# A change to a kernel

A Trainium2 kernel in Tile. Each change is traced through the code before it is run; then its result is given, and at the end why.

## The reference

~~~python
import math
import jax, jax.numpy as jnp
from jax import lax
import numpy as np
D_MODEL = 1024
BATCH = 1
SEQ = 512
DEPTH = 1
N_HEADS = 8
HEAD_DIM = D_MODEL // (2 * N_HEADS)
V_DIM = 2 * HEAD_DIM
ATT_QK_WIDTH = N_HEADS * 2 * HEAD_DIM
ATT_V_WIDTH = N_HEADS * V_DIM
ROPE_DIM = HEAD_DIM // 4
ROPE_THETA = 500000.0
Q_BLOCK = 128
POOL_WINDOWS = (2, 4, 8, 16)
N_POOL_GROUPS = 4
POOL_GROUP_IN = 128
POOL_WIDTH = N_POOL_GROUPS * POOL_GROUP_IN
POOL_GROUP_OUT = D_MODEL // N_POOL_GROUPS
N_BRANCHES = 2
D_FF = 4 * D_MODEL
IN_WIDTH = 2 * ATT_QK_WIDTH + ATT_V_WIDTH + POOL_WIDTH + N_BRANCHES * D_MODEL
RMS_EPS = 1e-6
kernel_name = "hybrid_diffattn_pool_gated_block"
def lambda_init(layer_idx):
    return 0.8 - 0.6 * math.exp(-0.3 * layer_idx)
def rmsnorm(x, g):
    xf = x.astype(jnp.float32)
    y = xf * lax.rsqrt(jnp.mean(xf * xf, axis=-1, keepdims=True) + RMS_EPS)
    return (y * g.astype(jnp.float32)).astype(x.dtype)
def rope_partial(t, cos, sin):
    half = ROPE_DIM // 2
    t1 = t[..., :half]
    t2 = t[..., half:ROPE_DIM]
    rest = t[..., ROPE_DIM:]
    return jnp.concatenate([t1 * cos - t2 * sin, t2 * cos + t1 * sin, rest], axis=-1)
def diff_attention(q, k, v, positions, lam, subln_g, lam_init):
    B, S = q.shape[0], q.shape[1]
    inv_freq = ROPE_THETA ** (-jnp.arange(0, ROPE_DIM, 2, dtype=jnp.float32) / ROPE_DIM)
    ang = positions.astype(jnp.float32)[..., None] * inv_freq
    cos = jnp.cos(ang)[:, :, None, :].astype(q.dtype)
    sin = jnp.sin(ang)[:, :, None, :].astype(q.dtype)
    q = rope_partial(q.reshape(B, S, N_HEADS * 2, HEAD_DIM), cos, sin).reshape(B, S, N_HEADS, 2, HEAD_DIM)
    k = rope_partial(k.reshape(B, S, N_HEADS * 2, HEAD_DIM), cos, sin).reshape(B, S, N_HEADS, 2, HEAD_DIM)
    q = q * (HEAD_DIM ** -0.5)
    outs = []
    for i in range(S // Q_BLOCK):
        q0 = i * Q_BLOCK
        kend = q0 + Q_BLOCK
        qb = q[:, q0:kend]
        kb = k[:, :kend]
        vb = v[:, :kend]
        s = jnp.einsum('bqhcd,bkhcd->bhcqk', qb, kb).astype(jnp.float32)
        mask = jnp.arange(kend)[None, :] <= (q0 + jnp.arange(Q_BLOCK))[:, None]
        s = jnp.where(mask, s, -jnp.inf)
        p = jax.nn.softmax(s, axis=-1)
        w = p[:, :, 0] - lam * p[:, :, 1]
        outs.append(jnp.einsum('bhqk,bkhd->bqhd', w.astype(v.dtype), vb))
    o = jnp.concatenate(outs, axis=1)
    o = rmsnorm(o, subln_g) * (1.0 - lam_init)
    return o.reshape(B, S, ATT_V_WIDTH)
def multiscale_pool(u, w_pool, pool_scale):
    B, S = u.shape[0], u.shape[1]
    uf = u.astype(jnp.float32).reshape(B, S, N_POOL_GROUPS, POOL_GROUP_IN)
    c = lax.cumsum(uf, axis=1)
    idx = jnp.arange(S)
    parts = []
    for g, w in enumerate(POOL_WINDOWS):
        cg = c[:, :, g]
        c_prev = jnp.pad(cg, ((0, 0), (w, 0), (0, 0)))[:, :S]
        cnt = jnp.minimum(idx + 1, w).astype(jnp.float32)[None, :, None]
        parts.append((cg - c_prev) / cnt - uf[:, :, g])
    d = jnp.stack(parts, axis=2).astype(u.dtype)
    y = jnp.einsum('bsgc,gcd->bsgd', d, w_pool).reshape(B, S, D_MODEL)
    return y * pool_scale
def setup_inputs(seed: int = 0) -> dict:
    key = jax.random.key(seed)
    ks = jax.random.split(key, 18)
    f32 = jnp.float32
    x = jax.random.normal(ks[0], (BATCH, SEQ, D_MODEL), f32)
    offs = jax.random.randint(ks[1], (BATCH, 1), 0, 1024, dtype=jnp.int32)
    positions = (offs + jnp.arange(SEQ, dtype=jnp.int32)[None, :]).astype(jnp.int32)
    gain = lambda k, n: 1.0 + 0.02 * jax.random.normal(k, (DEPTH, n), f32)
    return {
        "x": x,
        "positions": positions,
        "norm_attn_g": gain(ks[2], D_MODEL),
        "w_in": jax.random.normal(ks[3], (DEPTH, D_MODEL, IN_WIDTH), f32) * D_MODEL ** -0.5,
        "lam_q1": 0.1 * jax.random.normal(ks[4], (DEPTH, HEAD_DIM), f32),
        "lam_k1": 0.1 * jax.random.normal(ks[5], (DEPTH, HEAD_DIM), f32),
        "lam_q2": 0.1 * jax.random.normal(ks[6], (DEPTH, HEAD_DIM), f32),
        "lam_k2": 0.1 * jax.random.normal(ks[7], (DEPTH, HEAD_DIM), f32),
        "subln_g": gain(ks[8], V_DIM),
        "w_pool": jax.random.normal(ks[9], (DEPTH, N_POOL_GROUPS, POOL_GROUP_IN, POOL_GROUP_OUT), f32) * POOL_GROUP_IN ** -0.5,
        "pool_scale": 1.0 + 0.1 * jax.random.normal(ks[10], (DEPTH, D_MODEL), f32),
        "w_out": jax.random.normal(ks[11], (DEPTH, D_MODEL, D_MODEL), f32) * D_MODEL ** -0.5,
        "norm_mlp_g": gain(ks[12], D_MODEL),
        "w_up": jax.random.normal(ks[13], (DEPTH, D_MODEL, D_FF), f32) * D_MODEL ** -0.5,
        "w_down": jax.random.normal(ks[14], (DEPTH, D_FF, D_MODEL), f32) * D_FF ** -0.5,
        "final_norm_g": 1.0 + 0.02 * jax.random.normal(ks[15], (D_MODEL,), f32),
    }
def reference(x, positions, norm_attn_g, w_in, lam_q1, lam_k1, lam_q2, lam_k2, subln_g,
              w_pool, pool_scale, w_out, norm_mlp_g, w_up, w_down, final_norm_g):
    B, S = x.shape[0], x.shape[1]
    splits = np.cumsum([ATT_QK_WIDTH, ATT_QK_WIDTH, ATT_V_WIDTH, POOL_WIDTH]).tolist()
    for l in range(DEPTH):
        lam_init = lambda_init(l)
        h = rmsnorm(x, norm_attn_g[l])
        u = h @ w_in[l]
        u_q, u_k, u_v, u_pool, u_gate = jnp.split(u, splits, axis=-1)
        q = u_q.reshape(B, S, N_HEADS, 2, HEAD_DIM)
        k = u_k.reshape(B, S, N_HEADS, 2, HEAD_DIM)
        v = u_v.reshape(B, S, N_HEADS, V_DIM)
        lam = (jnp.exp(jnp.sum(lam_q1[l].astype(jnp.float32) * lam_k1[l].astype(jnp.float32)))
               - jnp.exp(jnp.sum(lam_q2[l].astype(jnp.float32) * lam_k2[l].astype(jnp.float32)))
               + lam_init)
        a = diff_attention(q, k, v, positions, lam, subln_g[l], lam_init)
        p = multiscale_pool(u_pool, w_pool[l], pool_scale[l])
        gates = jax.nn.sigmoid(u_gate.reshape(B, S, N_BRANCHES, D_MODEL))
        merged = gates[:, :, 0] * a + gates[:, :, 1] * p
        x = x + (merged @ w_out[l]).astype(x.dtype)
        h2 = rmsnorm(x, norm_mlp_g[l])
        z = jnp.square(jax.nn.relu(h2 @ w_up[l]))
        x = x + (z @ w_down[l]).astype(x.dtype)
    return rmsnorm(x, final_norm_g)
_drawn_inputs = setup_inputs
def setup_inputs(seed=0):
    import zlib
    import numpy as np
    out = dict(_drawn_inputs(seed))
    spreads = {}
    factors = {'norm_attn_g': 3.165,
     'lam_k1': 4.54,
     'lam_q2': 4.817,
     'subln_g': 18.518,
     'norm_mlp_g': 10.309,
     'final_norm_g': 22.911,
     'pool_scale': 2.833}
    for name, (base, spread) in spreads.items():
        noise = np.random.default_rng([zlib.crc32(name.encode()), seed]).standard_normal(out[name].shape)
        drawn = base * np.exp(spread * noise) if base else spread * noise
        out[name] = __import__('jax').numpy.asarray(drawn.astype(out[name].dtype))
    for name, factor in factors.items():
        out[name] = (out[name] * factor).astype(out[name].dtype)
    return out
~~~

## The kernel

This version passes the check below.

~~~python
import math
from contextlib import ExitStack
import numpy as np
import concourse.bass as bass
import concourse.tile as tile
from concourse import mybir
from concourse._compat import with_exitstack
from concourse.masks import make_identity
F32 = mybir.dt.float32
F32R = mybir.dt.float32r
I32 = mybir.dt.int32
AF = mybir.ActivationFunctionType
ALU = mybir.AluOpType
AX = mybir.AxisListType
P = 128
S = 512
D = 1024
NK = D // P
H = 8
NT = S // P
EPS = 1e-6
NCON = 313
LAM_INIT = 0.8 - 0.6 * math.exp(-0.3 * 0)
WINDOWS = (2, 4, 8, 16)
NEG = -3.0e38
MAGIC = 1.5 * 2.0**23
INV_FREQ = (1.0, 0.1939227432012558, 0.03760603070259094, 0.007292664609849453, 0.0014142135623842478,
            0.00027424818836152554, 5.3182957344688475e-05, 1.0313385246263351e-05)
def _pieces(v, n, bits=11):
    out = []
    for _ in range(n):
        e = math.floor(math.log2(abs(v)))
        q = 2.0 ** (e - bits + 1)
        p = math.floor(v / q) * q
        out.append(p)
        v -= p
    out.append(float(np.float32(v)))
    return out
SWAP = list(range(8, 16)) + list(range(0, 8)) + list(range(16, 32))
LAG = (2, 5, 7, 10, 12, 14, 15, 20)
@with_exitstack
def block_kernel(ctx, tc, xT, x_tok, gains, pos, consts, w_in, w_v, w_pool, w_out, w_up, w_dn, out):
    nc = tc.nc
    V, A, G, T = nc.vector, nc.scalar, nc.gpsimd, nc.tensor
    EXPLN = "natural_log_exp_and_others"
    A.preload_act_table_set(EXPLN)
    def after(later, earlier):
        tc.add_manual_dep(
            later.ins, earlier.ins.name,
            mybir.DependencyInfo(mybir.DependencyClass.NoSync, mybir.DependencyReason.DATA), reason="issue order",
        )
    ctx1 = ExitStack()
    cp = ctx.enter_context(tc.tile_pool(name="cp", bufs=1))
    big = ctx.enter_context(tc.tile_pool(name="big", bufs=1))
    wp = ctx.enter_context(tc.tile_pool(name="wp", bufs=1))
    cf = ctx1.enter_context(tc.tile_pool(name="cf", bufs=1))
    tp = ctx1.enter_context(tc.tile_pool(name="tp", bufs=1))
    ps = ctx.enter_context(tc.tile_pool(name="ps", bufs=1, space=bass.MemoryType.PSUM))
    def bank(i, name):
        return ps.tile([P, S], F32, tag=f"b{i}", name=name)
    class Rot:
        def __init__(self, ids):
            self.ids, self.n = ids, 0
        def __call__(self, name):
            b = bank(self.ids[self.n % len(self.ids)], name)
            self.n += 1
            return b
    def B16(slot, dt, name):
        return big.tile([P, NK, S], dt, tag=f"s{slot}", name=name)
    def tmp(tag, name, shape=(P, S), dt=F32, bufs=2):
        return tp.tile(list(shape), dt, tag=tag, name=name, bufs=bufs)
    def f(ap):
        return ap.bitcast(F32)
    def load_w(src, name, nsplit=1, parts=None):
        raw = wp.tile([P, 1024], F32, tag="wr", name=f"wr_{name}", bufs=3)
        if nsplit == 1:
            nc.sync.dma_start(out=raw, in_=src)
        else:
            w = 1024 // nsplit
            for i in range(nsplit)[parts or slice(None)]:
                nc.sync.dma_start(out=raw[:, i * w : (i + 1) * w], in_=src[:, i * w : (i + 1) * w])
        hi = wp.tile([P, 1024], F32R, tag="wh", name=f"wh_{name}", bufs=4)
        lo = wp.tile([P, 1024], F32R, tag="wl", name=f"wl_{name}", bufs=4)
        return raw, hi, lo
    def split_w(raw, hi, lo, sl=slice(0, 1024), eng=None):
        ins = A.copy(out=hi[:, sl], in_=raw[:, sl])
        (eng or G).tensor_tensor(out=lo[:, sl], in0=raw[:, sl], in1=f(hi)[:, sl], op=ALU.subtract)
        return ins
    def get_w(src, name, eng=None):
        raw, hi, lo = load_w(src, name)
        if eng == "dma":
            A.copy(out=hi, in_=raw)
            A.mul(out=lo, in_=f(hi), mul=-1.0)
            G.dma_start(out=lo, in_=src, accum_op=ALU.add)
        else:
            split_w(raw, hi, lo, eng=eng)
        return hi, lo
    def mm3(acc, hi, lo, rh, rl):
        for k in range(NK):
            c = slice(k * P, (k + 1) * P)
            T.matmul(acc, lhsT=hi[:, c], rhs=rh[:, k, :], start=k == 0, stop=False)
            T.matmul(acc, lhsT=hi[:, c], rhs=rl[:, k, :], start=False, stop=False)
        for k in range(NK):
            c = slice(k * P, (k + 1) * P)
            T.matmul(acc, lhsT=lo[:, c], rhs=rh[:, k, :], start=False, stop=k == NK - 1)
    con = cp.tile([P, NCON], F32, name="con")
    g1c, g2c, gfc, pscc = (con[:, 8 * i : 8 * i + 8] for i in range(4))
    wv0 = load_w(w_v[0, 0], "v0_0", 2, slice(0, 1))
    nc.sync.dma_start(out=g1c, in_=consts[:, 0:8])
    invc = con[:, 32:40]
    rcc = con[:, 40:56]
    lamv = con[:, 56:312].rearrange("p (a d) -> p a d", a=4)
    subc = con[:, 312:313]
    posi = cf.tile([P, NT], I32, name="posi")
    xh = B16(0, F32R, "xh")
    xl = B16(1, F32R, "xl")
    ident = cp.tile([P, P], F32, name="ident")
    make_identity(nc, ident)
    onesr = cp.tile([P, P], F32R, name="onesr")
    ones = f(onesr)
    G.memset(ones, 1.0)
    eps = cp.tile([P, 1], F32, name="eps")
    G.memset(eps, EPS)
    mask = cf.tile([P, S], F32, name="mask")
    G.memset(mask, 0.0)
    G.affine_select(
        out=mask[:, 384:512], in_=mask[:, 384:512], pattern=[[-1, P]],
        compare_op=ALU.is_ge, fill=NEG, base=0, channel_multiplier=1,
    )
    warm = bank(7, "warm")
    for _ in range(8):
        T.matmul(warm[:, :P], lhsT=ones, rhs=ones, start=True, stop=True)
    ssx = tmp("y", "ssx", bufs=1)
    vh = B16(2, F32R, "vh")
    vl = B16(3, F32R, "vl")
    rcol = cf.tile([P, NT, 2], F32, name="rcol")
    rb = cf.tile([P, S], F32, name="rb")
    gt0 = tmp("g", "gx0", (P, 4, S), bufs=1)
    def xprep(k):
        xt = gt0[:, k % 4, :]
        nc.sync.dma_start(out=xt, in_=xT[k])
        A.activation(out=xh[:, k, :], in_=xt, func=AF.Copy, scale=g1c[:, k : k + 1])
        V.scalar_tensor_tensor(
            out=xl[:, k, :], in0=xt, scalar=g1c[:, k : k + 1], in1=f(xh)[:, k, :],
            op0=ALU.mult, op1=ALU.subtract,
        )
    def xsquare(k):
        xt = gt0[:, k % 4, :]
        if k == 0:
            ins = A.activation(out=ssx, in_=xt, func=AF.Square)
        else:
            sq = tmp("sq", f"sq{k}")
            ins = A.activation(out=sq, in_=xt, func=AF.Square)
            G.tensor_tensor(out=ssx, in0=ssx, in1=sq, op=ALU.add)
        return ins
    def rsqrt(dst, src, t, n):
        A.activation(out=dst, in_=src, func=AF.Ln, scale=1.0 / n, bias=eps)
        A.activation(out=dst, in_=dst, func=AF.Exp, scale=-0.5)
        A.activation(out=t, in_=dst, func=AF.Square, scale=1.0 / math.sqrt(n))
        V.scalar_tensor_tensor(out=t, in0=src, scalar=n * EPS, in1=t, op0=ALU.add, op1=ALU.mult)
        V.scalar_tensor_tensor(out=dst, in0=t, scalar=-3.0, in1=dst, op0=ALU.add, op1=ALU.mult)
    for n in range(2):
        accs = [bank(4 * n + t, f"v{n}_{t}") for t in range(NT)]
        for kk in range(4):
            if n == 0:
                xprep(2 * kk)
            if n == 0 and kk == 0:
                raw, hi, lo = wv0
                nc.sync.dma_start(out=raw[:, 512:], in_=w_v[0, 0, :, 512:])
            else:
                raw, hi, lo = load_w(w_v[n, kk], f"v{n}_{kk}", 2 if n == 0 else 1)
            for k2 in range(2):
                if n == 0 and k2 == 1:
                    xprep(2 * kk + 1)
                sl = slice(k2 * 512, k2 * 512 + 512)
                split = split_w(raw, hi, lo, sl, eng=V)
                k = 2 * kk + k2
                for t in range(NT):
                    tsl = slice(t * P, t * P + P)
                    T.matmul(accs[t], lhsT=xh[:, k, tsl], rhs=hi[:, sl], start=k == 0, stop=False)
                    T.matmul(accs[t], lhsT=xh[:, k, tsl], rhs=lo[:, sl], start=False, stop=False)
                    T.matmul(accs[t], lhsT=xl[:, k, tsl], rhs=hi[:, sl], start=False, stop=k == NK - 1)
                if n == 0:
                    after(xsquare(k), split)
        if n == 0:
            pr = bank(4, "pr")
            T.matmul(pr, lhsT=ones, rhs=ssx, start=True, stop=True)
            rsqrt(rb, pr, tmp("sq", "nt1"), D)
            A.mul(out=rb, in_=rb, mul=-0.5)
            pc = bank(5, "pc")
            for t in range(NT):
                T.matmul(pc[:, 2 * t : 2 * t + 2], lhsT=ssx[:, t * P : t * P + P], rhs=ones[:, 0:2], start=True, stop=True)
            rct = cf.tile([P, NT, 2], F32, name="rct")
            rsqrt(rcol, pc[:, 0:8].rearrange("p (a b) -> p a b", a=NT), rct, D)
            A.mul(out=rcol, in_=rcol, mul=-0.5)
        for t in range(NT):
            vd = [v_[:, 4 * n : 4 * n + 4, t * P : t * P + P] for v_ in (vh, f(vh), vl)]
            av = accs[t].rearrange("p (h d) -> p h d", h=4)
            A.activation(out=vd[0], in_=av, func=AF.Copy, scale=rcol[:, t, 0:1])
            V.scalar_tensor_tensor(
                out=vd[2], in0=av, scalar=rcol[:, t, 0:1], in1=vd[1],
                op0=ALU.mult, op1=ALU.subtract,
            )
    nc.sync.dma_start(out=con[:, 8:], in_=consts[:, 8:])
    nc.sync.dma_start(out=posi, in_=pos)
    lpr = tmp("pb", "lpr", (P, 2, 64), bufs=1)
    V.tensor_tensor(out=lpr, in0=lamv[:, 0:2, :], in1=lamv[:, 2:4, :], op=ALU.mult)
    lsum = cf.tile([P, 2], F32, name="lsum")
    V.reduce_sum(out=lsum, in_=lpr, axis=AX.X)
    A.activation(out=lsum, in_=lsum, func=AF.Exp)
    lvec = cf.tile([P, 1], F32, name="lvec")
    V.tensor_tensor(out=lvec, in0=lsum[:, 1:2], in1=lsum[:, 0:1], op=ALU.subtract)
    V.tensor_scalar(out=lvec, in0=lvec, scalar1=-LAM_INIT, scalar2=None, op0=ALU.add)
    V.tensor_scalar(out=subc, in0=subc, scalar1=-0.5 * (1.0 - LAM_INIT), scalar2=None, op0=ALU.mult)
    sh = [P, NT, 8]
    posf = cf.tile([P, NT], F32, name="posf")
    V.tensor_copy(out=posf, in_=posi)
    r_ = cf.tile(sh, F32, name="r_")
    k_ = cf.tile(sh, F32, name="k_")
    kh_ = cf.tile(sh, F32, name="kh_")
    V.tensor_tensor(
        out=r_, in0=posf.rearrange("p (t o) -> p t o", o=1).to_broadcast(sh),
        in1=invc.rearrange("p (o f) -> p o f", o=1).to_broadcast(sh), op=ALU.mult,
    )
    def rnd(dst, src, scale):
        V.tensor_scalar(out=dst, in0=src, scalar1=scale, scalar2=MAGIC, op0=ALU.mult, op1=ALU.add)
        V.tensor_scalar(out=dst, in0=dst, scalar1=-MAGIC, scalar2=None, op0=ALU.add)
    def submul(kk, c):
        V.scalar_tensor_tensor(out=r_, in0=kk, scalar=-c, in1=r_, op0=ALU.mult, op1=ALU.add)
    TP = 2.0 * math.pi
    rnd(k_, r_, 1.0 / (TP * 4096))
    rnd(kh_, k_, 1.0 / 512)
    V.tensor_scalar(out=kh_, in0=kh_, scalar1=512.0, scalar2=None, op0=ALU.mult)
    V.tensor_tensor(out=k_, in0=k_, in1=kh_, op=ALU.subtract)
    for c in _pieces(TP * 4096, 3):
        submul(kh_, c)
        submul(k_, c)
    rnd(k_, r_, 1.0 / TP)
    for c in _pieces(TP, 2):
        submul(k_, c)
    arg = cf.tile([P, 2, NT, 8], F32, name="arg")
    V.tensor_scalar(out=k_, in0=r_, scalar1=-1.0, scalar2=math.pi, op0=ALU.mult, op1=ALU.add)
    V.tensor_tensor(out=kh_, in0=r_, in1=k_, op=ALU.min)
    V.tensor_scalar(out=k_, in0=r_, scalar1=-1.0, scalar2=-math.pi, op0=ALU.mult, op1=ALU.add)
    V.tensor_tensor(out=arg[:, 1], in0=kh_, in1=k_, op=ALU.max)
    V.tensor_scalar(out=k_, in0=r_, scalar1=-1.0, scalar2=None, op0=ALU.mult)
    V.tensor_tensor(out=k_, in0=k_, in1=r_, op=ALU.max)
    V.tensor_scalar(out=arg[:, 0], in0=k_, scalar1=-1.0, scalar2=math.pi / 2, op0=ALU.mult, op1=ALU.add)
    sn = A.activation(out=arg, in_=arg, func=AF.Sin)
    after(A.preload_act_table_set(EXPLN), sn)
    tabs = []
    for i, fill in ((0, 1.0), (1, 0.0)):
        tk = tmp("q1", f"rt{i}", (P, NT, 2, 8, 8))
        G.memset(tk, fill)
        for c in range(2):
            for x_ in range(2):
                sc = -1.0 if (i == 1 and x_ == 0) else 1.0
                V.tensor_scalar(out=tk[:, :, c, x_, :], in0=arg[:, i], scalar1=sc, scalar2=None, op0=ALU.mult)
        pt = bank((0, 1)[i], f"pt{i}")
        for t in range(NT):
            T.transpose(out=pt[:, t * P : t * P + P], in_=tk[:, t].rearrange("p c x f -> p (c x f)"), identity=ident)
        tab = cf.tile([P, S], F32, name=f"tab{i}")
        V.tensor_tensor(out=tab, in0=pt, in1=rb, op=ALU.mult)
        tabs.append(tab)
    cosR, sinR = tabs
    acc = Rot((0, 1, 2))
    sbk = Rot((3, 4))
    tbk = Rot((5, 6))
    obk = Rot((7,))
    mh, ml = vh, vl
    wt_all = big.tile([P, 2, NT, S], F32R, tag="s4", name="wt")
    def rope(acc_, name):
        q1 = tmp("q1", f"q1{name}")
        V.tensor_tensor(out=q1, in0=acc_, in1=cosR, op=ALU.mult)
        sw = tmp("sw", f"sw{name}")
        V.stream_shuffle(out=sw, in_=acc_, mask=SWAP)
        G.tensor_tensor(out=sw, in0=sw, in1=sinR, op=ALU.mult)
        V.tensor_tensor(out=q1, in0=q1, in1=sw, op=ALU.add)
        return q1
    def proj(m, name, eng=None):
        hi, lo = get_w(w_in[m], name, eng)
        a_ = acc(name)
        mm3(a_, hi, lo, xh, xl)
        return a_
    lo_, hi_ = slice(0, 64), slice(64, 128)
    kzs = [cf.tile([P, 2, S], F32R, name=f"kz{i}") for i in range(2)]
    for kz in kzs:
        G.memset(f(kz)[hi_, 0, :], 0.0)
        G.memset(f(kz)[lo_, 1, :], 0.0)
    def qk(h):
        qs = tp.tile([P, 2, S], F32R, tag="qs", name=f"qs{h}", bufs=2)
        ks = tp.tile([P, 2, S], F32R, tag="ks", name=f"ks{h}", bufs=2)
        kz = kzs[h % 2]
        q = rope(proj(h, f"q{h}", V), f"q{h}")
        for c, own, oth in ((0, lo_, hi_), (1, hi_, lo_)):
            A.copy(out=qs[own, c, :], in_=q[own])
            V.tensor_tensor(out=qs[oth, c, :], in0=q[own], in1=f(qs)[own, c, :], op=ALU.subtract)
        k = rope(proj(8 + h, f"k{h}", V), f"k{h}")
        for c, own, oth in ((0, lo_, hi_), (1, hi_, lo_)):
            A.copy(out=kz[own, c, :], in_=k[own])
        for c, own, oth in ((0, lo_, hi_), (1, hi_, lo_)):
            A.copy(out=ks[oth, c, :], in_=f(kz)[own, c, :])
            G.tensor_tensor(out=ks[own, c, :], in0=k[own], in1=f(kz)[own, c, :], op=ALU.subtract)
        return qs, ks, kz
    def attn(h, qs, ks, kz):
        wt = wt_all
        for i in range(NT):
            N = (i + 1) * P
            qsl = slice(i * P, i * P + P)
            pr = tmp(f"p{i}", f"p{h}_{i}", (P, 2, N), bufs=1)
            st = tmp("st", f"st{h}_{i}", (P, 6), bufs=3)
            for c in range(2):
                s_ = sbk(f"s{h}_{i}_{c}")
                T.matmul(s_[:, :N], lhsT=qs[:, c, qsl], rhs=ks[:, c, :N], start=True, stop=False)
                T.matmul(s_[:, :N], lhsT=qs[:, c, qsl], rhs=kz[:, c, :N], start=False, stop=True)
                V.tensor_tensor_reduce(
                    out=pr[:, c, :N], in0=s_[:, :N], in1=mask[:, S - N :], scale=-0.125, scalar=-NEG,
                    op0=ALU.add, op1=ALU.min, accum_out=st[:, c : c + 1],
                )
                A.activation(out=pr[:, c, :N], in_=pr[:, c, :N], func=AF.Exp, scale=-1.0,
                             bias=st[:, c : c + 1], accum_out=st[:, 2 + c : 3 + c])
            V.reciprocal(out=st[:, 4:6], in_=st[:, 2:4])
            V.tensor_scalar(out=st[:, 5:6], in0=st[:, 5:6], scalar1=lvec, scalar2=None, op0=ALU.mult)
            A.activation(out=pr[:, 1, :N], in_=pr[:, 1, :N], func=AF.Copy, scale=st[:, 5:6])
            V.scalar_tensor_tensor(out=pr[:, 0, :N], in0=pr[:, 0, :N], scalar=st[:, 4:5], in1=pr[:, 1, :N],
                                   op0=ALU.mult, op1=ALU.add)
            t_ = tbk(f"t{h}_{i}")
            for j in range(i + 1):
                T.transpose(out=t_[:, j * P : j * P + P], in_=pr[:, 0, j * P : j * P + P], identity=ident)
            tv = t_[:, :N].rearrange("p (j q) -> p j q", q=P)
            A.copy(out=wt[:, 0, : i + 1, qsl], in_=tv)
            V.tensor_tensor(out=wt[:, 1, : i + 1, qsl], in0=tv, in1=f(wt)[:, 0, : i + 1, qsl], op=ALU.subtract)
        o_ = obk(f"o{h}")
        n = 0
        for vv, ww in ((vh, 0), (vl, 0), (vh, 1)):
            for j in range(NT):
                T.matmul(o_[:, j * P :], lhsT=vv[:, h, j * P : j * P + P], rhs=wt[:, ww, j, j * P :], start=n == 0, stop=n == 11,
                         skip_group_check=True)
                n += 1
        o = tmp("o", f"o{h}", bufs=2)
        A.copy(out=o, in_=o_)
        sqh = tmp("sqh", f"sqh{h}", dt=F32R, bufs=1)
        A.activation(out=sqh, in_=o_, func=AF.Square)
        sql = tmp("y", f"sql{h}", dt=F32R, bufs=1)
        sq = tmp("sq", f"sqo{h}")
        (V if h == H - 1 else G).tensor_tensor(out=sq, in0=o, in1=o, op=ALU.mult)
        (V if h == H - 1 else G).tensor_tensor(out=sql, in0=sq, in1=f(sqh), op=ALU.subtract)
        ss = obk(f"ss{h}")
        T.matmul(ss, lhsT=onesr, rhs=sqh, start=True, stop=False)
        T.matmul(ss, lhsT=onesr, rhs=sql, start=False, stop=True)
        y = tmp("y", f"y{h}", bufs=1)
        rsqrt(y, ss, sq, P)
        if h == H - 1:
            return o, y
        V.scalar_tensor_tensor(out=o, in0=o, scalar=subc, in1=y, op0=ALU.mult, op1=ALU.mult)
        return o, None
    def pool(g):
        w = WINDOWS[g]
        a_ = proj(24 + g, f"u{g}", "dma")
        pad = tmp("u", f"u{g}", (P, 16 + S), bufs=1)
        G.memset(pad[:, :16], 0.0)
        u = pad[:, 16:]
        V.tensor_tensor(out=u, in0=a_, in1=rb, op=ALU.mult)
        bufs_ = [tmp("pa", f"pa{g}", (P, 16 + S), bufs=1), tmp("pb", f"pb{g}", (P, 16 + S), bufs=1)]
        for b_ in bufs_[:g]:
            G.memset(b_[:, :16], 0.0)
        cur, s_ = pad, 1
        n = 0
        while s_ < w:
            nxt = bufs_[n % 2]
            G.tensor_tensor(out=nxt[:, 16:], in0=cur[:, 16:], in1=cur[:, 16 - s_ : 16 + S - s_], op=ALU.add)
            cur, s_, n = nxt, 2 * s_, n + 1
        win = cur[:, 16:]
        d = bufs_[n % 2][:, 16:]
        V.scalar_tensor_tensor(out=d, in0=win, scalar=1.0 / w, in1=u, op0=ALU.mult, op1=ALU.subtract)
        V.tensor_tensor(out=d[:, :w], in0=win[:, :w], in1=rcc[:, :w], op=ALU.mult)
        V.tensor_tensor(out=d[:, :w], in0=d[:, :w], in1=u[:, :w], op=ALU.subtract)
        dh = tmp("dh", f"dh{g}", dt=F32R, bufs=1)
        dl = tmp("dl", f"dl{g}", dt=F32R, bufs=1)
        A.copy(out=dh, in_=d)
        V.tensor_tensor(out=dl, in0=d, in1=f(dh), op=ALU.subtract)
        wr = tmp("sq", f"wpr{g}", (P, 256))
        nc.sync.dma_start(out=wr, in_=w_pool[:, g, :])
        wph = wt_all[:, 0, 2, 0:256]
        wpl = wt_all[:, 1, 2, 0:256]
        A.copy(out=wph, in_=wr)
        V.tensor_tensor(out=wpl, in0=wr, in1=f(wph), op=ALU.subtract)
        return dh, dl, wph, wpl
    def gate(m, name, dst):
        a_ = proj(m, name, "dma")
        V.tensor_tensor(out=dst, in0=a_, in1=rb, op=ALU.mult)
    def merge(h, a, sa, sp, dh, dl, wph, wpl):
        a, y = a
        if y is not None:
            V.scalar_tensor_tensor(out=a, in0=a, scalar=subc, in1=sa, op0=ALU.mult, op1=ALU.mult)
            V.tensor_tensor(out=a, in0=a, in1=y, op=ALU.mult)
        else:
            G.tensor_tensor(out=a, in0=a, in1=sa, op=ALU.mult)
        p_ = acc(f"pp{h}")
        c = slice((h % 2) * P, (h % 2) * P + P)
        T.matmul(p_, lhsT=wph[:, c], rhs=dh, start=True, stop=False)
        T.matmul(p_, lhsT=wph[:, c], rhs=dl, start=False, stop=False)
        T.matmul(p_, lhsT=wpl[:, c], rhs=dh, start=False, stop=True)
        V.scalar_tensor_tensor(out=sp, in0=p_, scalar=pscc[:, h : h + 1], in1=sp, op0=ALU.mult, op1=ALU.mult)
        V.tensor_tensor(out=a, in0=a, in1=sp, op=ALU.add)
        A.copy(out=mh[:, h, :], in_=a)
        V.tensor_tensor(out=ml[:, h, :], in0=a, in1=f(mh)[:, h, :], op=ALU.subtract)
    state = {}
    def filler_list():
        for g in range(4):
            def p_(g=g):
                state["gt", g] = tmp("g", f"g{g}", (P, 4, S), bufs=1)
                state["p", g] = pool(g)
            yield p_
            for i in range(4):
                h = 2 * g + i // 2
                def g_(g=g, i=i, h=h):
                    gate((28, 36)[i % 2] + h, ("ga", "gp")[i % 2] + str(h), state["gt", g][:, i])
                    if i == 3:
                        gt = state["gt", g]
                        sg = A.activation(out=gt, in_=gt, func=AF.Sigmoid)
                        after(A.preload_act_table_set(EXPLN), sg)
                yield g_
    fillers = list(filler_list())
    nf = 0
    outs = {}
    cur = qk(0)
    for h in range(H):
        outs[h] = attn(h, *cur)
        cur = qk(h + 1) if h < H - 1 else None
        while nf < LAG[h]:
            fillers[nf]()
            nf += 1
            if nf % 5 == 0:
                g = nf // 5 - 1
                gt = state["gt", g]
                for i in range(2):
                    merge(2 * g + i, outs[2 * g + i], gt[:, 2 * i], gt[:, 2 * i + 1], *state["p", g])
    ctx1.close()
    bk = ctx.enter_context(tc.tile_pool(name="bk", bufs=1, reuse_waits="tile"))
    acc = Rot(tuple(range(8)))
    x1 = big.tile([P, NT, D], F32, tag="s0", name="x1")
    gh = B16(1, F32R, "x1gh")
    gl = B16(4, F32R, "x1gl")
    st = cp.tile([P, NT, 8], F32, name="st2")
    def gain(i):
        g = bk.tile([P, D], F32, tag="gb", name=f"gain{i}", bufs=1)
        nc.sync.dma_start(out=g, in_=gains[i])
        A.mul(out=g, in_=g, mul=-0.5)
        return g
    h2 = bk.tile([P, NT, D], F32, tag="zfl", name="h2", bufs=1)
    def square(t, n, junk):
        A.activation(out=junk, in_=x1[:, t, n * 512 : n * 512 + 512], func=AF.Square, accum_out=st[:, t, n : n + 1])
    def row_early(t, n):
        V.tensor_scalar(out=st[:, t, 2:3], in0=st[:, t, n : n + 1], scalar1=1.0 / D, scalar2=EPS, op0=ALU.mult, op1=ALU.add)
        V.tensor_scalar(out=st[:, t, 3:4], in0=st[:, t, n : n + 1], scalar1=D * EPS, scalar2=None, op0=ALU.add)
    def row_scale(t, n):
        src, r, u = (st[:, t, i : i + 1] for i in (n, 4, 5))
        A.activation(out=r, in_=src, func=AF.Ln, scale=1.0 / D, bias=st[:, t, 2:3])
        A.activation(out=r, in_=r, func=AF.Exp, scale=-0.5)
        A.activation(out=u, in_=r, func=AF.Square, scale=1.0 / math.sqrt(D))
        V.scalar_tensor_tensor(out=u, in0=src, scalar=st[:, t, 3:4], in1=u, op0=ALU.add, op1=ALU.mult)
        V.scalar_tensor_tensor(out=r, in0=u, scalar=-3.0, in1=r, op0=ALU.add, op1=ALU.mult)
        return r
    def mm_rows(a_, t, k, w, start, stop):
        hi, lo = w
        sl, tsl = slice((k % 2) * 512, (k % 2) * 512 + 512), slice(t * P, t * P + P)
        T.matmul(a_, lhsT=mh[:, k, tsl], rhs=hi[:, sl], start=start, stop=False)
        T.matmul(a_, lhsT=mh[:, k, tsl], rhs=lo[:, sl], start=False, stop=False)
        T.matmul(a_, lhsT=ml[:, k, tsl], rhs=hi[:, sl], start=False, stop=stop)
    def x1_add(t, n, a_):
        xs = x1[:, t, n * 512 : n * 512 + 512]
        V.tensor_tensor(out=xs, in0=a_, in1=xs, op=ALU.add)
        square(t, n, h2[:, t, :512])
    po = [acc(f"po0_{t}") for t in range(NT)]
    for kk in range(4):
        w = get_w(w_out[0, kk], f"o0_{kk}", V if kk % 2 else None)
        for k in (2 * kk, 2 * kk + 1):
            for t in range(NT):
                mm_rows(po[t], t, k, w, k == 0, k == NK - 1)
    for t in range(NT):
        nc.sync.dma_start(out=x1[:, t, :], in_=x_tok[t])
    for t in range(NT):
        x1_add(t, 0, po[t])
        row_early(t, 0)
    g2b = gain(0)
    ws = [get_w(w_out[1, kk], f"o1_{kk}", V if kk % 2 else None) for kk in range(4)]
    for t in range(NT):
        a_ = acc(f"po1_{t}")
        for k in range(NK):
            mm_rows(a_, t, k, ws[k // 2], k == 0, k == NK - 1)
        x1_add(t, 1, a_)
        V.scalar_tensor_tensor(out=h2[:, t], in0=x1[:, t, :], scalar=row_scale(t, 1), in1=g2b, op0=ALU.mult, op1=ALU.mult)
        for b in range(2):
            pt = acc(f"h2T{t}_{b}")
            for j in range(4):
                k = 4 * b + j
                T.transpose(out=pt[:, j * P : j * P + P], in_=h2[:, t, k * P : k * P + P], identity=ident)
            pv = pt.rearrange("p (j q) -> p j q", q=P)
            dst = [g_[:, 4 * b : 4 * b + 4, t * P : t * P + P] for g_ in (gh, f(gh), gl)]
            A.copy(out=dst[0], in_=pv)
            V.tensor_tensor(out=dst[2], in0=pv, in1=dst[1], op=ALU.subtract)
    HS = S // 2
    A11, S3, A12, A22, S1, S2, S4, A21 = range(8)
    zfh = bk.tile([P, 7, 4, HS], F32R, name="zfh")
    zfl = bk.tile([P, 7, 4, HS], F32R, tag="zfl", name="zfl", bufs=1)
    zr = big.tile([P, 2, 8, HS], F32, tag="s3", name="zr")
    accu = big.tile([P, 4, 2, 512], F32, tag="s2", name="accu")
    U, yr = accu[:, 0], accu[:, 1]
    def up_mm(a_, w, t0, t1):
        mm3(a_[:, t0:t1], *w, gh[:, :, t0:t1], gl[:, :, t0:t1])
    def z_of(q, m, a_):
        F, p = zr[:, (m // 2) % 2], m // 2
        y = yr[:, m % 2]
        A.activation(out=y, in_=a_, func=AF.Relu)
        yv = y.rearrange("p (c t) -> p c t", c=2)
        if m % 2 == 0:
            A.activation(out=F[:, 0::7, :], in_=yv, func=AF.Square)
            V.tensor_tensor(out=F[:, S3], in0=F[:, A11], in1=F[:, A21], op=ALU.subtract)
            sl = slice(0, 2)
        else:
            A.activation(out=F[:, 2:4, :], in_=yv, func=AF.Square)
            V.tensor_tensor(out=F[:, S1], in0=F[:, A22], in1=F[:, A21], op=ALU.subtract)
            V.scalar_tensor_tensor(out=F[:, S2], in0=F[:, S1], scalar=-1.0, in1=F[:, A11], op0=ALU.mult, op1=ALU.subtract)
            V.scalar_tensor_tensor(out=F[:, S4], in0=F[:, S2], scalar=-1.0, in1=F[:, A12], op0=ALU.mult, op1=ALU.subtract)
            sl = slice(2, 7)
        A.copy(out=zfh[:, sl, p, :], in_=F[:, sl])
        V.tensor_tensor(out=zfl[:, sl, p, :], in0=F[:, sl], in1=f(zfh)[:, sl, p, :], op=ALU.subtract)
    def up(q):
        first = 2 if q == 0 else 0
        wu = {m: get_w(w_up[q * 8 + m], f"up{q}_{m}", V) for m in range(first)}
        pu = {m: acc(f"pu{q}_{m}") for m in range(first)}
        for t0 in (0, HS):
            for m in range(first):
                up_mm(pu[m], wu[m], t0, t0 + HS)
        for m in range(8):
            if m >= first:
                wu[m] = get_w(w_up[q * 8 + m], f"up{q}_{m}", V)
                pu[m] = acc(f"pu{q}_{m}")
                up_mm(pu[m], wu[m], 0, S)
            z_of(q, m, pu[m])
    def down(q):
        def raw(b, name, tag, pool):
            out_ = []
            for c in range(2):
                r_ = pool.tile([P, 1024], F32, tag=tag, name=f"wr_{name}{q}_{c}", bufs={"wr": 3, "wr2": 4}[tag])
                nc.sync.dma_start(out=r_, in_=w_dn[q, b, c])
                out_.append(r_)
            return out_
        def parts(rs, name, eng):
            out_ = []
            for c in range(2):
                hi = wp.tile([P, 1024], F32R, tag="wh", name=f"wh_{name}{q}_{c}", bufs=4)
                lo = wp.tile([P, 1024], F32R, tag="wl", name=f"wl_{name}{q}_{c}", bufs=4)
                split_w(rs[c], hi, lo, eng=eng)
                out_.append((hi, lo))
            return out_
        def plus(rs, b):
            for c in range(2):
                G.dma_start(out=rs[c], in_=w_dn[q, b, c], accum_op=ALU.add)
        def product(form, w, name, onto=None, inner=True, stop=True):
            pa = onto or [acc(f"{name}{q}_{a}") for a in range(2)]
            order = [(p, a) for p in range(4) for a in range(2)] if inner else [(p, a) for a in range(2) for p in range(4)]
            for p, a in order:
                hi, lo = w[p // 2]
                sl, tsl = slice((p % 2) * 512, (p % 2) * 512 + 512), slice(a * P, a * P + P)
                zh, zl = zfh[:, form, p, tsl], zfl[:, form, p, tsl]
                T.matmul(pa[a], lhsT=zh, rhs=hi[:, sl], start=p == 0 and onto is None, stop=False, skip_group_check=True)
                T.matmul(pa[a], lhsT=zh, rhs=lo[:, sl], start=False, stop=False, skip_group_check=True)
                T.matmul(pa[a], lhsT=zl, rhs=hi[:, sl], start=False, stop=p == 3 and stop, skip_group_check=True)
            return pa
        def to_x1(pa, r, n):
            for a in range(2):
                xs = x1[:, 2 * r + a, n * 512 : n * 512 + 512]
                V.tensor_tensor(out=xs, in0=xs, in1=pa[a], op=(ALU.add, ALU.subtract)[n])
        last = q == 3
        Us = [U[:, a] for a in range(2)]
        x_ = raw(3, "b22", "wr2", bk)
        plus(x_, 1)
        m1 = product(A11, parts(raw(0, "b11", "wr", wp), "b11", V), "m1", stop=False)
        t1 = raw(1, "b12", "wr2", bk)
        plus(t1, 0)
        to_x1(m1, 0, 0)
        w = parts(x_, "t3", V)
        plus(x_, 0)
        m7 = product(S3, w, "m7", stop=False)
        to_x1(m7, 1, 1)
        w = parts(x_, "t2", V)
        plus(x_, 2)
        m6 = product(S2, w, "m6", onto=m1)
        for a in range(2):
            if q == 0:
                A.copy(out=Us[a], in_=m6[a])
            else:
                V.tensor_tensor(out=Us[a], in0=m6[a], in1=Us[a], op=ALU.add)
        m5 = product(S1, parts(t1, "t1", V), "m5", stop=False)
        to_x1(m5, 1, 1)
        if last:
            for r, n in ((1, 1), (0, 1), (1, 0)):
                to_x1(Us, r, n)
            for t in (2, 3):
                square(t, 1, yr[:, 0])
                row_early(t, 1)
        to_x1(product(A12, parts(raw(2, "b21", "wr", wp), "b21", V), "m2"), 0, 0)
        if last:
            for t in (0, 1):
                square(t, 0, yr[:, 0])
                row_early(t, 0)
        m3 = product(S4, parts(raw(3, "b22b", "wr", wp), "b22", V), "m3", onto=m5)
        to_x1(m3, 0, 1)
        if last:
            for t in (2, 3):
                V.tensor_tensor(out=x1[:, t, 512:], in0=x1[:, t, 512:], in1=gfb[:, 512:], op=ALU.mult)
            for t in (0, 1):
                square(t, 1, yr[:, 1])
                finish(t, 1)
        m4 = product(A22, parts(x_, "t4", V), "m4", onto=m7, inner=not last)
        if not last:
            to_x1(m4, 1, 0)
            return
        for a in range(2):
            xs = x1[:, 2 + a, :512]
            V.tensor_tensor(out=xs, in0=m4[a], in1=xs, op=ALU.add)
            square(2 + a, 0, yr[:, 0])
            finish(2 + a, 0)
    def finish(t, n):
        r = row_scale(t, n)
        for i in (0, 1):
            xs, gs = x1[:, t, i * 512 : i * 512 + 512], gfb[:, i * 512 : i * 512 + 512]
            if n == 0 and i == 1:
                A.activation(out=xs, in_=xs, func=AF.Copy, scale=r)
            else:
                V.scalar_tensor_tensor(out=xs, in0=xs, scalar=r, in1=gs, op0=ALU.mult, op1=ALU.mult)
            nc.sync.dma_start(out=out[t, :, i * 512 : i * 512 + 512], in_=xs)
    for q in range(4):
        up(q)
        if q == 3:
            gfb = gain(1)
        down(q)
def kernel(x, positions, norm_attn_g, w_in, lam_q1, lam_k1, lam_q2, lam_k2, subln_g,
           w_pool, pool_scale, w_out, norm_mlp_g, w_up, w_down, final_norm_g):
    import concourse.bacc as bacc
    from concourse.bass_utils import run_bass_kernel_spmd
    a = np.asarray
    c = np.ascontiguousarray
    def col(v):
        return c(a(v).reshape(-1, P).T)
    def mtiles(w):
        k, m = w.shape
        return c(w.reshape(k // P, P, m // P, P).transpose(2, 1, 0, 3).reshape(m // P, P, k))
    w_in0 = a(w_in)[0]
    inv = np.array(INV_FREQ, np.float32)
    lam4 = np.stack([a(lam_q1)[0], a(lam_q2)[0], a(lam_k1)[0], a(lam_k2)[0]])
    wd = a(w_down)[0].reshape(4, 2, 2, 2, P, 2, 512).transpose(0, 3, 5, 1, 4, 2, 6).reshape(4, 4, 2, P, 1024)
    con = np.concatenate(
        [col(a(v).reshape(-1)) for v in (norm_attn_g, norm_mlp_g, final_norm_g, pool_scale)]
        + [np.broadcast_to(v.astype(np.float32), (P, v.size)) for v in (
            inv, np.float32(1) / np.arange(1, 17, dtype=np.float32), lam4.reshape(-1))]
        + [col(a(subln_g)[0])], axis=1)
    arrays = {
        "xT": c(a(x)[0].T.reshape(NK, P, S)),
        "x_tok": c(a(x)[0].reshape(NT, P, D)),
        "gains": c(np.stack([np.broadcast_to(a(v).reshape(-1), (P, D)) for v in (norm_mlp_g, final_norm_g)])),
        "pos": c(a(positions)[0].reshape(NT, P).T),
        "consts": c(con),
        "w_in": mtiles(w_in0),
        "w_v": c(w_in0[:, 2048:3072].reshape(4, 2, P, 2, 512).transpose(3, 0, 2, 1, 4).reshape(2, 4, P, 1024)),
        "w_pool": c(a(w_pool)[0].transpose(1, 0, 2)),
        "w_out": c(a(w_out)[0].reshape(4, 2, P, 2, 512).transpose(3, 0, 2, 1, 4).reshape(2, 4, P, 1024)),
        "w_up": mtiles(a(w_up)[0]),
        "w_dn": c(wd),
    }
    nc = bacc.Bacc("TRN2", target_bir_lowering=False, num_devices=1)
    args = [
        nc.dram_tensor(n, v.shape, mybir.dt.from_np(v.dtype), kind="ExternalInput").ap()
        for n, v in arrays.items()
    ]
    args.append(nc.dram_tensor("out", (NT, P, D), F32, kind="ExternalOutput").ap())
    with tile.TileContext(nc, schedule_with_timeline_sim=True) as tc:
        block_kernel(tc, *args)
    r = run_bass_kernel_spmd(nc, [arrays], core_ids=[0])
    return c(r.results[0]["out"].reshape(S, D))[None]
~~~

## The check

Each version is built for the chip and then run in the instruction-level simulator with its race detector on. The run must end, and the outputs must be finite and agree with the reference within bounds. A version can fail by a data race, a semaphore race, a deadlock, NaN or inf, wrong values, a read of memory that it has not written, or a refusal by the build. The simulator fills memory that was never written with NaN and refuses most reads of bytes that still belong to an earlier tile. Tile gives a tile its slot at its first write; tiles of one tag take their slots in the order in which the code first writes them, while other ready work may be reordered; a deadlock over slots is found when the kernel is built.

## Change 1, to the kernel above

~~~diff
--- before.py
+++ after.py
@@ -446,21 +446,19 @@
     def gain(i):
         g = bk.tile([P, D], F32, tag="gb", name=f"gain{i}", bufs=1)
         nc.sync.dma_start(out=g, in_=gains[i])
-        A.mul(out=g, in_=g, mul=-0.5)
+        A.mul(out=g, in_=g, mul=-0.5 * math.sqrt(D))
         return g
     h2 = bk.tile([P, NT, D], F32, tag="zfl", name="h2", bufs=1)
     def square(t, n, junk):
         A.activation(out=junk, in_=x1[:, t, n * 512 : n * 512 + 512], func=AF.Square, accum_out=st[:, t, n : n + 1])
     def row_early(t, n):
-        V.tensor_scalar(out=st[:, t, 2:3], in0=st[:, t, n : n + 1], scalar1=1.0 / D, scalar2=EPS, op0=ALU.mult, op1=ALU.add)
         V.tensor_scalar(out=st[:, t, 3:4], in0=st[:, t, n : n + 1], scalar1=D * EPS, scalar2=None, op0=ALU.add)
     def row_scale(t, n):
-        src, r, u = (st[:, t, i : i + 1] for i in (n, 4, 5))
-        A.activation(out=r, in_=src, func=AF.Ln, scale=1.0 / D, bias=st[:, t, 2:3])
-        A.activation(out=r, in_=r, func=AF.Exp, scale=-0.5)
-        A.activation(out=u, in_=r, func=AF.Square, scale=1.0 / math.sqrt(D))
-        V.scalar_tensor_tensor(out=u, in0=src, scalar=st[:, t, 3:4], in1=u, op0=ALU.add, op1=ALU.mult)
-        V.scalar_tensor_tensor(out=r, in0=u, scalar=-3.0, in1=r, op0=ALU.add, op1=ALU.mult)
+        src, e, r, u = (st[:, t, i : i + 1] for i in (n, 3, 4, 5))
+        V.tensor_scalar(out=r, in0=src, scalar1=e, scalar2=-0.5, op0=ALU.add, op1=ALU.mult)
+        V.scalar_tensor_tensor(out=u, in0=src, scalar=e, in1=r, op0=ALU.add, op1=ALU.mult)
+        V.tensor_scalar(out=u, in0=u, scalar1=r, scalar2=-3.0, op0=ALU.mult, op1=ALU.add)
+        V.tensor_scalar(out=r, in0=u, scalar1=r, scalar2=None, op0=ALU.mult)
         return r
     def mm_rows(a_, t, k, w, start, stop):
         hi, lo = w
~~~

### Trace

**Step 1. The diff, hunk by hunk.**
- `gain(i)`: the constant on the [P, 1024] gain tile (tag "gb") goes from `-0.5` to `-0.5 * math.sqrt(D)`, that is -16.
- `row_early`: the write of `st[:, t, 2:3]` is removed; the write of `st[:, t, 3:4]` stays.
- `row_scale`: three ScalarE activations (Ln, Exp, Square) and two VectorE operations give way to four VectorE operations on `st` columns n, 3, 4 and 5.
- No PSUM bank, pool tag, shape or DMA changes, and no explicit semaphore exists in this part.

**Step 2. Readers of the dropped column.** Does anything still read `st[:, t, 2:3]`? Its reader was `bias=st[:, t, 2:3]` in the removed Ln line. The new tuple is `(n, 3, 4, 5)`, and the `st[...]` users printed are `square` (column n), `row_early` (n and 3) and `row_scale`. No reader of column 2 is left.

**Step 3. Writers of the columns now read.** For the first use, the loop `x1_add(t, 0, po[t])` then `row_early(t, 0)` writes columns 0 and 3 for t = 0..3. Then `x1_add(t, 1, a_)` writes column 1 before `row_scale(t, 1)` reads columns 1 and 3.

For the final norm with q == 3, rows 2 and 3 take `square(t, 1, ...)` and `row_early(t, 1)`, later `square(2 + a, 0, ...)` and `finish(2 + a, 0)`. Rows 0 and 1 take `square(t, 0, ...)`, `row_early(t, 0)`, then `square(t, 1, ...)` and `finish(t, 1)`. In each case column 3 belongs to the other half and is written first. Columns 4 and 5 are written by the first two new lines before they are read. No unwritten byte is read.

**Step 4. Operand legality.** `V.tensor_scalar(out=r, in0=src, scalar1=e, scalar2=-0.5, ...)` takes one pointer scalar and one immediate. The Trainium skill's VectorE page allows a scalar operand to be either an fp32 immediate or a [P, 1] operand; here `e` is [P, 1] fp32 in SBUF. The third line has the same mix with `r`, the fourth a pointer alone. All operands span partitions 0 to 127, so they start in one quadrant. `u` and `r` as exact in-place outputs are elementwise on a single column. Nothing here is a ground for refusal.

**Step 5. Ordering of the four lines.** They form a chain of same-engine read-after-write on [P, 1] columns: `r` is the next line's in1, then `u` and `r` feed the third line, with `r` as a pointer scalar. The VectorE page warns that a [P, 1] statistic used as the next operation's scalar is read stale without a semaphore. These are ordinary accesses of the tile `st` outside any `tile_critical`, so Tile records each dependency and emits its waits. The ScalarE-to-VectorE edge from `accum_out=st[:, t, n : n + 1]` is tracked the same way. No race follows.

**Step 6. What does the new `row_scale` compute?** Let s be the half sum in `src`, e the other half sum plus D·EPS, and T = s + e, which is D times (mean square + EPS).

The old code: r0 = exp(-0.5·ln(T/D)), u = T·r0²/D ≈ 1, r = (u - 3)·r0 ≈ -2·r0. With the gain times -0.5 this gives r0·g.

The new code, line by line:
- `op0=ALU.add, op1=ALU.mult` with `scalar2=-0.5`: r = -0.5·T.
- `(src + e) * r`: u = -0.5·T².
- `u * r - 3`: u = 0.25·T³ - 3.
- `u * r`: r = -(0.25·T³ - 3)·0.5·T, about -T⁴/8.

The gain factor -0.5·sqrt(D) and the "-3.0" fit r being T to the power -0.5 after the first line: then u·r is 1, u is -2, r is -2/sqrt(T), and the product with -0.5·sqrt(D)·g is g·sqrt(D/T). The first line, however, multiplies by -0.5; it raises nothing to a power. No line computes a reciprocal or a root, so the scale grows as T⁴ rather than falling as 1/sqrt(T).

**Step 7. Finite or not? Magnitude of T.** The attention branch is RMS-normalised per head, then multiplied by subln_g (near 18.518) and 0.8, so about 14.8. The gates are sigmoids of values of spread near 3.2, whose mean square is about 0.4. That gives a mean square near 85 for this branch. The pool branch, scaled by 2.833 on a spread near 3, adds roughly 25. `w_out` with 1/sqrt(D) entries preserves this, and x adds 1. The mean square of x1 is near 110 and T is about 1.1e5.

Then T⁴/8 is about 1.8e19, and r is about -1.8e19, still finite in fp32. The gain norm_mlp_g near 10.3 times -16 is about -165. So `h2` is about 10 · 1.8e19 · 165, or 3e22, also finite.

**Step 8. Forward through the MLP.** The transposes and the hi/lo split leave values near 3e22 in `gh`. `up_mm` with entries of spread 1/32 over 1024 terms gives sums near 3e22. `A.activation(out=y, in_=a_, func=AF.Relu)` keeps the positive half. Then `A.activation(out=F[:, 0::7, :], in_=yv, func=AF.Square)` yields about 1e45, above the fp32 maximum of 3.4e38: inf.

How far off would the estimate have to be? Overflow needs an up value of only 1.8e19. Since h2 scales as T^4.5, T would have to be lower by a factor of about five in every row to stay finite. The gains are fixed factors, so that margin holds.

Next, `F[:, S3] = F[:, A11] - F[:, A21]` forms inf minus inf, hence NaN, wherever both halves overflow. The split `F - f(zfh)` also makes NaN from any inf. `product` spreads these into every row sum, and `to_x1` puts them into x1, so the outputs are not finite either.

**Step 9. The remaining place.** The final norm uses the same `row_scale`, reached only after the NaN exists. Dropping Ln and Exp removes ScalarE uses and leaves no wait unmatched, since Tile generates the waits.

**Step 10. Weighing.** Allocation, ordering and coverage closed. The fault is arithmetic: a multiply stands where an inverse square root is required, on every schedule. Wrong finite values in `h2` come first as numbers, but the first thing a check can meet is the inf in the squared ReLU, then NaN through `S3` and `zfl`. The forecast is inf or NaN, with merely wrong values as the distant alternative.

Verdict before the run: it produces NaN or inf (chance of passing: 2 in 100).

### Result

The version produced NaN or inf.

~~~text
NonfiniteError: dt.float32@accu_3345_set+1024:[[4096, 128], [1, 512]]_acted has 32984 nonfinite elements, 50.32958984375%
~~~

## Trying a fix

Steps 6 and 8 found this. The access on `accu` at offset 1024 with [1, 512] is `yr[:, 0]`, likely as squared; 32984 nonfinite of 65536 is its positive half. The first line of `row_scale` must supply the power -0.5 that the gain and "-3.0" assume.

~~~diff
--- before.py
+++ after.py
@@ -456,5 +456,5 @@
     def row_scale(t, n):
         src, e, r, u = (st[:, t, i : i + 1] for i in (n, 3, 4, 5))
-        V.tensor_scalar(out=r, in0=src, scalar1=e, scalar2=-0.5, op0=ALU.add, op1=ALU.mult)
+        V.tensor_scalar(out=r, in0=src, scalar1=e, scalar2=-0.5, op0=ALU.add, op1=ALU.pow)
         V.scalar_tensor_tensor(out=u, in0=src, scalar=e, in1=r, op0=ALU.add, op1=ALU.mult)
         V.tensor_scalar(out=u, in0=u, scalar1=r, scalar2=-3.0, op0=ALU.mult, op1=ALU.add)
~~~

With `ALU.pow`, r is T to the power -0.5, u is T·r, and u·r - 3 is about -2. The result -2/sqrt(T) times the gain factor -0.5·sqrt(D) gives the norm, and this Newton step corrects a rough power. Both norms use the same line. Tiles and dependencies stay as they are. The risk is that the build refuses `pow` as a second operation after a pointer scalar; no printed line uses it. Chance of passing: 90 in 100.

The patched version was refused by the build.

~~~text
DOES NOT COMPILE: (TensorScalarPtr: I-3185)Source Kernel "kernel:"File "kernel.py",line 458 [INTERNAL_ERROR] [NCC_IXCG864] ISA check failed
 6# 0x00005584F115359B in bin/walrus_driver
[cut]
~~~

### A second try, on top of the first

The cause of the first try stands, but its patch fell short: the build refused it before any value was computed, so the arithmetic is untested. The message names a `TensorScalarPtr` at line 458 of kernel.py. The diff's after side puts `def gain(i):` at 446, and counting down from there makes 458 the patched first line of `row_scale`. The same form with `ALU.mult` had been built and run, and only the operation changed, so `ALU.pow` with this form on VectorE is what the ISA check rejects. The trace after the error is cut and names no field. A repair has to supply T to the power -0.5 with accepted operations. ScalarE's Ln, with `e` as bias, and Exp were built in the original kernel. The remaining VectorE lines, the dropped Square and column 2, and the folded gain stay.

~~~diff
--- before.py
+++ after.py
@@ -456,5 +456,6 @@
     def row_scale(t, n):
         src, e, r, u = (st[:, t, i : i + 1] for i in (n, 3, 4, 5))
-        V.tensor_scalar(out=r, in0=src, scalar1=e, scalar2=-0.5, op0=ALU.add, op1=ALU.pow)
+        A.activation(out=r, in_=src, func=AF.Ln, bias=e)
+        A.activation(out=r, in_=r, func=AF.Exp, scale=-0.5)
         V.scalar_tensor_tensor(out=u, in0=src, scalar=e, in1=r, op0=ALU.add, op1=ALU.mult)
         V.tensor_scalar(out=u, in0=u, scalar1=r, scalar2=-3.0, op0=ALU.mult, op1=ALU.add)
~~~

Ln of src + e is ln T, and Exp of -0.5 times it gives T to the power -0.5, about 0.003 at T near 1.1e5. The three VectorE lines then give -2/sqrt(T) with the rough error squared away, and the gain supplies -0.5·sqrt(D). Both functions are in the set already preloaded, and `e` is written before each use. The residual risk is Ln's accuracy at the larger T of the final norm, which the Newton step largely absorbs. Chance of passing: 95 in 100.

The patched version passed the check.

The run confirms that `AF.Ln` and `AF.Exp` supply the inverse root which the gain and the three VectorE lines assume; the patched version was not run on a chip. The patch cures the fault and gives up the part of the change that moved the root off ScalarE. The last cause's "with `e` as bias" is false of the original, which had `scale=1.0 / D, bias=st[:, t, 2:3]`. Both norms share `row_scale`, so no other place needs mending.

## Why change 1 failed

The deciding rule is the code's own arithmetic: the refinement u·r - 3 holds only for a start near T to the power -0.5, and `op1=ALU.mult` with -0.5 gives none. Before the change, `AF.Ln` and `AF.Exp` gave a start near T/D to the power -0.5, which the 1/D in the old `AF.Square` line matched, so `h2` was normalised and the same squared ReLU was harmless. A chip would be harmed too, since the skill pages give both engines FP32 compute (not run).

The first try met a second fault. An operation correct in arithmetic must also be one the build accepts in that instruction on that engine. `ALU.mult` passed the build in this form; with `ALU.pow` alone changed, it was refused. The rule comes from that run, which leaves `ALU.pow` in another form or on another engine open.

The trace in hindsight. The forecast was right. Step 6 decided it by evaluating the four lines, and step 8 placed the overflow at the squared ReLU, before the `S3` subtraction. Step 7's magnitudes are estimates, but they recompute: 14.8² · 0.4 is near 88, 1.1e5 to the fourth over 8 is 1.8e19, and the margin of step 8, (3e22 / 1.8e19) to the power 1/4.5, is about 5.2. The result settles the doubt of step 8 whether the values stay finite. Step 4 holds for the operations in the change and says nothing of `ALU.pow`, which the build refused in the first try. The patched version, with Ln and Exp before the three VectorE lines, bears out step 6's reading of what the gain and "-3.0" expect.

To carry over. When a change replaces a transcendental root by vector operations, evaluate each `op0` and `op1` symbolically and check that some line really produces the inverse root which the following refinement and constants assume, by an operation that the build accepts on that engine.
